# A change to a kernel

A Trainium2 kernel in raw Bass. Each change is traced through the code before it is run; then its result is given, and at the end why.

## The inputs

From the reference program:

~~~python
D_MODEL = 1024
BATCH = 1
SEQ = 128
DEPTH = 2
DEC_BATCH = 1
DEC_SEQ = 128
PAST_LEN = 128
GRID_W = 64
N_EVEN = (DEPTH + 1) // 2
N_ODD = DEPTH // 2
MLA_HEADS = 8
QK_NOPE = 64
QK_ROPE = 32
QK_HEAD = QK_NOPE + QK_ROPE
V_HEAD = 64
Q_LORA = 256
KV_LORA = 128
ROPE_THETA = 10000.0
MLA_WIDTH = MLA_HEADS * V_HEAD
SC_GROUPS = 8
SC_WIDTH = D_MODEL // 2
SC_KERNEL = 3
IN0_WIDTH = Q_LORA + KV_LORA + QK_ROPE + 3 * SC_WIDTH
IN0_SPLITS = (Q_LORA, Q_LORA + KV_LORA, Q_LORA + KV_LORA + QK_ROPE,
              Q_LORA + KV_LORA + QK_ROPE + SC_WIDTH, Q_LORA + KV_LORA + QK_ROPE + 2 * SC_WIDTH)
CONF_KERNEL = 31
D_FF = 2816
N_EXPERTS = 8
TOP_K = 2
D_FF_EXPERT = 3584
Q_BLOCK = 128
EPS = 1e-6
kernel_name = "hybrid_mla_shortconv_conformer_moe_dit_step"
~~~

The reference program's inputs, by name, type and shape:

~~~text
x_prompt: float32 [1, 128, 1024]
x_sample: float32 [1, 128, 1024]
cache_ckv: float32 [1, 1, 128, 128]
cache_kpe: float32 [1, 1, 128, 32]
c: float32 [1, 1024]
c_ctx: float32 [1024]
ada_w: float32 [2, 1024, 6144]
ada_b: float32 [2, 6144]
norm_mix: float32 [2, 1024]
norm_ffn: float32 [2, 1024]
w_in: float32 [1, 1024, 1952]
q_a_norm: float32 [1, 256]
w_qb: float32 [1, 256, 768]
kv_a_norm: float32 [1, 128]
w_kvb: float32 [1, 128, 1024]
q_norm: float32 [1, 96]
k_norm: float32 [1, 96]
w_sc: float32 [1, 3, 512]
w_o: float32 [1, 1024, 1024]
ffn_gu: float32 [1, 1024, 5632]
ffn_down: float32 [1, 2816, 1024]
conv_pw1: float32 [1, 1024, 2048]
conv_pw1_b: float32 [1, 2048]
conv_dw: float32 [1, 31, 1024]
conv_dw_b: float32 [1, 1024]
conv_ln_g: float32 [1, 1024]
conv_ln_b: float32 [1, 1024]
conv_pw2: float32 [1, 1024, 1024]
conv_pw2_b: float32 [1, 1024]
router: float32 [1, 1024, 8]
moe_gu: float32 [1, 8, 1024, 7168]
moe_down: float32 [1, 8, 3584, 1024]
~~~

## The kernel

This version passes the check below. Parts that the changes do not touch are left out, as marked.

~~~python
import concourse.bass as bass
from concourse import mybir
from contextlib import ExitStack
F32 = mybir.dt.float32
F32R = mybir.dt.float32r
I32 = mybir.dt.int32
ALU = mybir.AluOpType
ACT = mybir.ActivationFunctionType
AX = mybir.AxisListType.X
P = 128
D = 1024
KT = D // P
KH = KT // 2
TILES = 2
TOK = TILES * P
HEADS, NOPE, ROPE, VH = 8, 64, 32, 64
QK = NOPE + ROPE
Q_LORA, KV_LORA = 256, 128
SC = 512
SCC = SC // P
TAPS = 31
PAD = TAPS // 2
D_FF, D_FFE, EXPERTS = 2816, 3584, 8
UNIT = 256
UC = UNIT // P
EPS = 1e-6
SCALE = float(QK) ** -0.5
# ... lines 28 to 34 stand in the diff
C_ID, C_BEFORE, C_ONES, C_IOTA = 0, P, 2 * P, 3 * P
C_COS = 4 * P
C_SIN = C_COS + ROPE
C_SEL = C_SIN + ROPE
C_END = C_SEL + 2 * GC
COLS = {}
_c = 0
for _name, _n in (("cond", 2 * KT), ("gain", 4 * KT), ("ada_b", 12 * KT), ("pw1_b", 2 * KT), ("pw2_b", KT), ("dw_b", KT), ("ln_g", KT),
                  ("ln_b", KT), ("w_sc", 3 * SCC), ("q_a", 2), ("kv_a", 1), ("head_gain", 4), ("rope_gain", 4 * ROPE),
                  ("taps", TAPS * KT), ("router", KT * EXPERTS)):
# ... lines 45 to 51 stand in the diff
KSS_C = HSS_C + 5 * HEADS
MAX_C = KSS_C + 4
SUM_C = MAX_C + 2 * HEADS
INV_C = SUM_C + 2 * HEADS
def ffn_stream(units):
    out = []
    for u in range(units):
        out += [("a", u), ("b", u)]
        if u >= 2:
            out.append(("d", u - 2))
    return out + [("d", units - 2), ("d", units - 1)]
FFN_UNITS = D_FF // UNIT
def plan():
    order = []
    def ada(g, k0, k1):
        order.extend([("ada", g, k) for k in range(k0, k1)])
    ada(0, 0, 5)
    order.append(("win", 0, 0))
# ... lines 70 to 92 left out
    order.extend([("pw2", 0, 0), ("pw2", 0, 1)])
    ada(5, 6, 8)
    order.extend([("pw2", 1, 0), ("pw2", 1, 1)])
    return order
ORDER = plan()
STREAM = {p: n for n, p in enumerate(ORDER)}
DIRECT = [p for p in ORDER if p[0] == "ada"]
SPLIT = [p for p in ORDER if p[0] != "ada"]
NUM = {p: n for n, p in enumerate(SPLIT)}
DNUM = {p: n for n, p in enumerate(DIRECT)}
# ... lines 103 to 106 left out
NUM_E = {p: n for n, p in enumerate(STREAM_E)}
# ... lines 108 to 113 left out
def build(nc, t, outs):
    ctx = ExitStack()
    with ctx:
        def sb(name, shape, dt=F32, where=None):
            return (where or ctx).enter_context(nc.sbuf_tensor(name, shape, dt))
        ring = ExitStack()
        raw = sb("raw", [P, RAWS, PIECE], where=ring)
# ... lines 121 to 124 left out
        hid = sb("hid", [P, KT, TOK])
        hidH = sb("hidH", [P, KT, TOK], F32R)
        hidL = sb("hidL", [P, KT, TOK], F32R)
        ph = ExitStack()
        upH = sb("upH", [P, 2, UC, TOK], F32R, where=ph)
        upL = sb("upL", [P, 2, UC, TOK], F32R, where=ph)
        ph.close()
        ph = ExitStack()
        vTpad = sb("vTpad", [P, SCC, TILES, P + 2], where=ph)
        ph.close()
        sb("up_space", [P, 4 * UC * TOK])
        ph = ExitStack()
        gate = sb("gate", [P, TILES, D], where=ph)
        xrow = sb("xrow", [P, TILES, D], where=ph)
        tokH = sb("tokH", [P, TILES, D], F32R, where=ph)
        tokL = sb("tokL", [P, TILES, D], F32R, where=ph)
        outH = sb("outH", [P, D], F32R, where=ph)
        outL = sb("outL", [P, D], F32R, where=ph)
        eact = sb("eact", [P, 2, UNIT], where=ph)
        pick = sb("pick", [P, TILES, P], where=ph)
        pickR = sb("pickR", [P, TILES, P], F32R, where=ph)
        backR = sb("backR", [P, TILES, P], F32R, where=ph)
        route = sb("route", [P, EXPERTS, 4], where=ph)
        rt = sb("rt", [P, 16, TILES, EXPERTS], where=ph)
        ecol = sb("ecol", [P, 4], where=ph)
        gcol = sb("gcol", [P, 4], where=ph)
        flag = sb("flag", [1, 1], I32, where=ph)
        ph.close()
        ph = ExitStack()
        qT = sb("qT", [QK, TILES, HEADS, P], where=ph)
        kT = sb("kT", [QK, 3, HEADS, P], where=ph)
        work = sb("work", [P, 4 * HEADS * QK], where=ph)
        vals = sb("vals", [P, 3, HEADS, VH], where=ph)
        gbT = sb("gbT", [P, SCC, TOK], where=ph)
        zq = sb("zq", [P, 2, TOK], where=ph)
        zc = sb("zc", [P, 3, P], where=ph)
        zp = sb("zp", [P, TOK], where=ph)
        kpe = sb("kpe", [P, 3, ROPE], where=ph)
        kpe_t = sb("kpe_t", [P, 3, ROPE], where=ph)
        rope_t = sb("rope_t", [P, HEADS, ROPE], where=ph)
        rope_tab = sb("rope_tab", [P, 4, ROPE], where=ph)
        ph.close()
        ph = ExitStack()
        act = sb("act", [P, 2, UC, TOK], where=ph)
        ph.close()
        ph = ExitStack()
        sb("row_space", [P, 2 * TILES * D], where=ph)
        uT = sb("uT", [P, KT, TILES, P + 2 * PAD], where=ph)
# ... lines 173 to 178 stand in the diff
        par = sb("par", [P, NPAR])
        cond = sb("cond", [P, KT, 32])
        mod = sb("mod", [P, 2, 6, KT, 2])
        aff = sb("aff", [P, KT, 2])
        gate_b = sb("gate_b", [P, 512])
        lgT = sb("lgT", [EXPERTS, TOK])
        pw2_gb = sb("pw2_gb", [P, KT, 2])
        ada4 = sb("ada4", [P, 512])
        rd = sb("rd", [P, 4, P])
        small = sb("small", [P, 160])
        gate_d = nc.dram_tensor("gate_rows", (TILES, D), F32).ap()
        bank = ctx.enter_context(nc.psum_tensor("bank", [P, 8, 512], F32))
        ident = const[:, C_ID:C_ID + P]
        ones = const[:, C_ONES:C_ONES + P]
        hid4 = hid[:, :, :].rearrange("p k (t n) -> p k t n", t=TILES)
        xhat = hid[:, :, :].rearrange("p k n -> p (k n)").rearrange("p (t d) -> p t d", t=TILES)
        heads_raw = work[:, 0:2 * HEADS * QK].rearrange("p (s h d) -> p s h d", s=2, h=HEADS)
        heads_sq = work[:, 2 * HEADS * QK:4 * HEADS * QK].rearrange("p (s h d) -> p s h d", s=2, h=HEADS)
        prob_c = work[:, 0:HEADS * P].rearrange("p (h n) -> p h n", h=HEADS)
        prob_l = work[:, HEADS * P:3 * HEADS * P].rearrange("p (h n) -> p h n", h=HEADS)
        probT = hid[:, 0:4, :].rearrange("p k n -> p (k n)").rearrange("p (g m n) -> p g m n", g=2, m=4)
        gcT = hid[:, 0:SCC, :]
        slotH, slotL = hidH[:, :, 0:P], hidL[:, :, 0:P]
        def pcol(name, shape=None):
            v = par[:, COLS[name][0]:COLS[name][1]]
            return v if shape is None else v.rearrange("p (a b) -> p a b", a=shape[0])
        taps = pcol("taps")
        router_w = pcol("router", (KT, EXPERTS))
        sems = {}
        def S(name):
            if name not in sems:
                sems[name] = ctx.enter_context(nc.semaphore(name))
            return sems[name]
# ... lines 212 to 214 left out
            def mark(self, ins, name):
                ins.then_inc(S(name), 1)
                self.n[name] = self.n.get(name, 0) + 1
                return self.n[name]
# ... lines 219 to 255 left out
        def _(sp):
            def load(n, piece):
# ... lines 258 to 266 left out
                if kind in ("ffn", "pw1") and piece[1] != "d":
                    w, ff = (t["ffn_gu"][0], D_FF) if kind == "ffn" else (t["conv_pw1"][0], D)
                    dst = w_slot(raw, slot, (KH, 2, UNIT))
                    g, u = gu_parts(w, ff, piece[2], "ab".index(piece[1]))
                    sp.dma_start(dst[:, :, 0, :], g).then_inc(arrived, 16)
                    sp.dma_start(dst[:, :, 1, :], u).then_inc(arrived, 16)
                    return
                if kind == "ffn":
                    dst = w_slot(raw, slot, (UC, D))
                    src = t["ffn_down"][0].rearrange("(u c p) n -> u p c n", p=P, c=UC)[piece[2]]
                elif kind == "ada":
                    (l, q), k = divmod(piece[1], 3), piece[2]
                    dst = raw[:, slot, :]
                    src = t["ada_w"][l][k * P:(k + 1) * P, q * GROUP:(q + 1) * GROUP]
                elif kind == "win":
                    dst = w_slot(raw, slot, (KH, SC))
                    src = col_part(t["w_in"][0], piece[2], W_CHUNK[piece[1]], SC)
                elif kind == "qb":
                    dst = w_slot(raw, slot, (2, HEADS * QK))
                    src = t["w_qb"][0].rearrange("(k p) n -> p k n", p=P)
                elif kind == "kvb":
                    dst = w_slot(raw, slot, (1, D))
                    src = t["w_kvb"][0].rearrange("(k p) n -> p k n", p=P)
                else:
                    w = t["w_o"][0] if kind == "wo" else t["conv_pw2"][0]
                    dst = w_slot(raw, slot, (KH, 512))
                    src = col_part(w, piece[2], piece[1] * 512, 512)
                sp.dma_start(dst, src).then_inc(arrived, 16)
            for n, piece in enumerate(ORDER):
# ... lines 296 to 318 left out
            def write_out(passes):
                for i, (h, tt) in enumerate([(h, tt) for h in range(2) for tt in range(TILES)]):
# ... lines 321 to 342 left out
        @block.gpsimd
        def _(pool):
            st = Steps(pool)
            st.do(pool.memset(small[:, 0:8], -0.5), "exponent")
            def inverse_root(c0, cw):
                pool.wait_ge(S("ms_ready"), st.n.get("rstd_ready", 0) + 1)
                st.mark(pool.tensor_tensor(small[:, c0:c0 + cw], small[:, c0:c0 + cw], small[:, 0:cw], ALU.pow),
                        "rstd_ready")
            inverse_root(NORM_C, 2)
            inverse_root(LAT_C, 4)
            pool.wait_ge(S("ckv_ready"), 1)
            pool.dma_start(outs[2], zc[:, 0, :]).then_inc(S("state_out"), 16)
            pool.dma_start(outs[3], zp[0:ROPE, 0:P]).then_inc(S("state_out"), 16)
            for i in range(5):
                inverse_root(HEAD_C + HEADS * i, HEADS)
            inverse_root(NORM_C, 2)
            inverse_root(NORM_C, 2)
            for half, p0 in enumerate((64, 96)):
                src = t["ada_b"][1:2, 5 * D + half * 512:5 * D + (half + 1) * 512]
                for tt in range(TILES):
                    pool.dma_start(gate_b[p0 + tt:p0 + tt + 1, :], src).then_inc(S("gate_bias"), 16)
            b0 = COLS["pw2_b"][0]
            pool.wait_ge(S("ada_out"), 10)
            st.do(pool.tensor_tensor(pw2_gb[:, :, :], mod[:, 1, 2], par[:, b0:b0 + KT].unsqueeze(2).to_broadcast(
                [P, KT, 2]), ALU.mult), "pw2_bias")
            pool.wait_ge(S("residual"), 8)
            st.mark(pool.tensor_tensor(
# ... lines 370 to 375 stand in the diff
            for half, p0 in enumerate((64, 96)):
                pool.dma_start(gate_d[:, half * 512:(half + 1) * 512], gate_b[p0:p0 + TILES, :]).then_inc(S("gate_kept"), 16)
            pool.wait_ge(S("gate_kept"), 32)
            for tt in range(TILES):
                pool.dma_start(gate[:, tt, :], gate_d[tt:tt + 1, :].partition_broadcast(P)).then_inc(S("gate_in"), 16)
            pool.wait_ge(S("state_out"), 32)
        @block.scalar
        def _(a):
            st = Steps(a)
            a.dma_start(par[:, :], t["params"]).then_inc(S("par_in"), 16)
            a.dma_start(const[:, :], t["table"]).then_inc(S("const_in"), 16)
            for h in range(2):
                a.dma_start(xT[:, h * KH:(h + 1) * KH, :], t["x"][:, h * KH:(h + 1) * KH, :]).then_inc(S(f"x_in{h}"), 16)
            a.dma_start(zc[:, 2, :], t["cache_ckv"]).then_inc(S("cache_in"), 16)
            a.dma_start(kpe[:, 2, :], t["cache_kpe"]).then_inc(S("cache_in"), 16)
            def high_part(n, w=PIECE):
                m = STREAM[SPLIT[n]]
                a.wait_ge(S(f"raw_in{m % RAWS}"), arrived_value(m))
                if n >= SPLITS:
                    a.wait_ge(S("piece_used"), n - SPLITS + 1)
                a.activation(high[:, n % SPLITS, 0:w], raw[:, m % RAWS, 0:w], ACT.Copy).then_inc(S("high_ready"), 1)
            def named(*piece):
                high_part(NUM[piece], width(piece))
            def square_pair(i, p):
# ... lines 400 to 403 left out
                st.mark(a.activation(hid[:, 2 * p:2 * p + 2, :], xT[:, 2 * p:2 * p + 2, :], ACT.Square), "sq")
            def modulate_latents(i, k):
# ... lines 406 to 408 left out
                st.mark(a.activation(hid4[:, k, 1, :], hid4[:, k, 1, :], ACT.Identity,
                                     bias=mod[:, l, 3 * w, k, 1:2], scale=aff[:, k, 1:2]), "hid_lat")
            def hidden_high(i, k):
                a.wait_ge(S("hid_ctx"), KT * i + k + 1)
                a.wait_ge(S("hid_lat"), KT * i + k + 1)
                st.mark(a.activation(hidH[:, k, :], hid[:, k, :], ACT.Copy), "n_high")
# ... lines 415 to 435 left out
            st.mark(a.activation(cat(zq[:, :, :]), bank[:, 0, :], ACT.Copy), "z_out")
            st.mark(a.activation(cat(zc[:, 0:2, :]), bank[:, 1, 0:TOK], ACT.Copy), "z_out")
            st.mark(a.activation(zp[0:ROPE, :], bank[0:ROPE, 1, TOK:2 * TOK], ACT.Copy), "z_out")
            named("win", 2, 1)
            a.wait_ge(S("qlat_ready"), 2)
            st.mark(a.activation(upH[:, 0, :, :], zq[:, :, :], ACT.Copy), "lat_high")
            a.wait_ge(S("ckv_ready"), 1)
            a.wait_ge(S("cache_in"), 32)
            st.mark(a.activation(cat(upH[:, 1, :, :])[:, 0:3 * P], cat(zc[:, :, :]), ACT.Copy), "lat_high")
            named("qb")
            product(a, "win", 2, 1)
            for h in range(2):
                st.mark(a.activation(cat(gcT[:, 2 * h:2 * h + 2, :]), bank[:, 4 + h, :], ACT.Copy), "gc_ready")
# ... lines 449 to 470 left out
            def values_out(j):
# ... lines 472 to 475 left out
                st.mark(a.activation(vals[:, j], kv_heads(j)[:, :, NOPE:], ACT.Copy), "vals_ready")
            def head_transposes_out(i):
                dst = qT[:, i] if i < 2 else kT[:, i - 2]
                g = COLS["head_gain"][0] + (0, 1, 2, 3, 2)[i]
                for half in range(2):
                    a.wait_ge(S("heads_T"), 2 * i + half + 1)
                    st.mark(a.activation(cat(dst[:, half * 4:half * 4 + 4, :]), bank[0:QK, 7, :], ACT.Copy,
                                         scale=par[0:QK, g:g + 1]), "heads_out")
# ... lines 484 to 501 left out
            for h in range(HEADS):
                st.mark(a.activation(prob_c[:, h, :], bank[:, h // 4, (h % 4) * P:(h % 4 + 1) * P], ACT.Exp,
                                     bias=small[:, MAX_C + h:MAX_C + h + 1], scale=SCALE,
                                     accum_out=small[:, SUM_C + h:SUM_C + h + 1]), "exp_c")
            a.wait_ge(S("max_ready"), 2)
            for h in range(HEADS):
                m, s = MAX_C + HEADS + h, SUM_C + HEADS + h
                st.mark(a.activation(prob_l[:, h, :], bank[:, 2 + h // 2, (h % 2) * 256:(h % 2 + 1) * 256], ACT.Exp,
                                     bias=small[:, m:m + 1], scale=SCALE, accum_out=small[:, s:s + 1]), "exp_l")
            def probabilities_out(g):
# ... lines 512 to 514 left out
                st.mark(a.activation(cat(probT[:, g % 2]), bank[:, 4 + g % 2, :], ACT.Copy), "probT_ready")
# ... lines 516 to 519 left out
            for h in range(2):
                st.mark(a.activation(cat(gbT[:, 2 * h:2 * h + 2, :]), bank[:, h, :], ACT.Copy), "gb_ready")
# ... lines 522 to 524 left out
            st.mark(a.activation(hidH[:, 4:8, :], hid[:, 4:8, :], ACT.Copy), "sc_high")
# ... lines 526 to 528 left out
            for tt in range(TILES):
                a.wait_ge(S("pv_group"), 2 if tt == 0 else 6)
                st.mark(a.activation(hidH[:, 0:4, tt * P:(tt + 1) * P],
                                     bank[:, 2 + tt, :].rearrange("p (c n) -> p c n", c=4), ACT.Copy), "at_high")
# ... lines 533 to 540 left out
            def ffn_high(i0, i1):
                for piece in FFN_STREAM[i0:i1]:
                    named(*piece)
            ffn_high(2, 3)
            for u in range(FFN_UNITS):
# ... lines 546 to 552 left out
                if u >= 2:
                    product(a, "ffn", "d", u - 2)
                st.mark(a.activation(cat(upH[:, u % 2]), cat(act[:, u % 2]), ACT.Copy), "ffn_high")
                if u == 0:
                    ffn_high(3, 5)
            named("pw1", "a", 0)
            named("pw1", "b", 0)
            for p in range(4):
                square_pair(2, p)
            modulate_split(2, {})
            def glu_gate(u):
                b0 = 2 - 2 * (u % 2)
                product(a, "pw1", "b", u)
                if u:
                    a.wait_ge(S("glu_ready"), UC * u)
                for c in range(UC):
                    k = u * UC + c
                    b = COLS["pw1_b"][0] + KT + k
# ... lines 571 to 596 stand in the diff
            named("pw2", 1, 0)
            for p in range(4):
                a.wait_ge(S("ln_scaled"), p + 1)
                for k in (2 * p, 2 * p + 1):
                    g, b = COLS["ln_g"][0] + k, COLS["ln_b"][0] + k
                    st.mark(a.activation(hid[:, k, :], hid[:, k, :], ACT.Silu, bias=par[:, b:b + 1],
                                         scale=par[:, g:g + 1]), "ln_silu")
                for k in (2 * p, 2 * p + 1):
                    a.wait_ge(S("ln_silu"), k + 1)
                    st.mark(a.activation(hidH[:, k, :], hid[:, k, :], ACT.Copy), "ln_high")
            named("pw2", 1, 1)
            def first_expert(kind, u):
                i = NUM_E[(kind, u)]
                n, m = N_DENSE + i, N_SPLIT + i
                a.wait_ge(S(f"raw_in{n % RAWS}"), expert_value(N_DENSE, i)[0])
                a.wait_ge(S("piece_used"), m - SPLITS + 1)
                a.activation(high[:, m % SPLITS, :], raw[:, n % RAWS, :], ACT.Copy).then_inc(S("high_ready"), 1)
            first_expert("a", 0)
# ... lines 615 to 621 left out
            st.mark(a.activation(lgT[:, :], bank[0:EXPERTS, 6, 0:TOK], ACT.Copy), "logits_out")
            for tt in range(TILES):
                a.wait_ge(S("tok_T"), tt + 1)
                st.mark(a.activation(tokH[:, tt, :], cat(bank[:, 2 * tt:2 * tt + 2, :]), ACT.Copy), "tok_high")
            a.wait_ge(S("x_T"), 1)
            st.mark(a.activation(xrow[:, 0, :], cat(bank[:, 4:6, :]), ACT.Copy), "x_row")
            a.wait_ge(S("top2_diff"), 1)
            st.mark(a.activation(small[:, 2:4], small[:, 0:2], ACT.Exp), "top2_exp")
            def experts(first, split, passes):
                ge = passes * EXPERTS
                def picked(e):
                    a.wait_ge(S("pick_ready"), e + (ge + 1))
                    a.activation(pickR[:, :, :], pick[:, :, :], ACT.Copy).then_inc(S("pickR_ready"), 1)
                def gather_out(e):
                    for part, dst in enumerate((slotH, slotL)):
                        for kh in range(2):
                            i = 2 * part + kh
                            a.wait_ge(S("gathered"), e * 4 + (4 * ge + i + 1))
                            a.activation(dst[:, kh * KH:(kh + 1) * KH, :],
                                         bank[:, (6, 0)[part] + kh, :].rearrange("p (k n) -> p k n", k=KH),
                                         ACT.Copy).then_inc(S("slot_ready"), 1)
                def part(e, kind, u):
# ... lines 644 to 648 left out
                    a.activation(high[:, m % SPLITS, :], raw[:, n % RAWS, :], ACT.Copy).then_inc(S("high_ready"), 1)
# ... lines 650 to 652 left out
                def act_high(e, w):
# ... lines 654 to 656 left out
                    a.activation(upH[:, w % 2, :, 0:P], bank[:, 2 + w % 2, 0:UNIT].rearrange(
                        "p (c n) -> p c n", c=UC), ACT.Copy).then_inc(S("e_high"), 1)
                def parts(e, i0, i1, last=True):
                    for i in range(i0, i1):
# ... lines 661 to 664 left out
                def body(e, last):
                    for u in range(1, UNITS_E):
# ... lines 667 to 669 left out
                        if u == 5:
                            a.wait_ge(S("back_T"), e + (ge + 1))
                            a.activation(cat(backR[:, :, :]), bank[:, 6, 0:TILES * P], ACT.Copy).then_inc(
# ... lines 673 to 680 left out
                    for h in range(2):
                        a.wait_ge(S("piece_used"), e * PER_E + (split + PER_E))
                        a.activation(outH[:, h * 512:(h + 1) * 512], bank[:, 4 + h, :], ACT.Copy).then_inc(
# ... lines 684 to 690 left out
                if not passes:
                    a.wait_ge(S("x_T"), 2)
                    st.mark(a.activation(xrow[:, 1, :], cat(bank[:, 4:6, :]), ACT.Copy), "x_row")
# ... lines 694 to 706 left out
        def _(v):
# ... lines 708 to 712 left out
            def named(*piece):
                low_part(NUM[piece], width(piece))
            def tile_sums(b, c0):
                return bank[:, b, c0:c0 + 2 * TILES].rearrange("p (t c) -> p t c", c=2)[:, :, 0]
            def root_mean(src, n):
                st.mark(v.tensor_scalar(small[:, NORM_C:NORM_C + TILES], src, 1.0 / n, EPS, ALU.mult, ALU.add),
                        "ms_ready")
            def spread(c0, n, roots):
                v.wait_ge(S("rstd_ready"), roots)
                for i in range(n):
                    st.mark(v.tensor_scalar(rd[:, i, :], ident, small[:, c0 + i:c0 + i + 1], None, ALU.mult), "rd_ready")
# ... lines 724 to 729 left out
            def scaled(i, p):
                v.wait_ge(S("bc_ready"), (1, 3, 4, 6)[i])
                st.mark(v.tensor_tensor(hid[:, 2 * p:2 * p + 2, :], xT[:, 2 * p:2 * p + 2, :],
                                        bank[:, 7, TOK:2 * TOK].unsqueeze(1).to_broadcast([P, 2, TOK]), ALU.mult),
                        "t_ready")
            def gain_scale(i):
                l, w = i // 2, i % 2
                g0 = COLS["gain"][0] + i * KT
                g = par[:, g0:g0 + KT].unsqueeze(2).to_broadcast([P, KT, 2])
                st.do(v.scalar_tensor_tensor(aff[:, :, :], mod[:, l, 3 * w + 1], 1.0, g, ALU.add, ALU.mult),
                      "aff_ready")
            def modulate_context(i, k):
                l, w = i // 2, i % 2
                v.wait_ge(S("t_ready"), 4 * i + k // 2 + 1)
                st.mark(v.tensor_scalar(hid4[:, k, 0, :], hid4[:, k, 0, :], aff[:, k, 0:1], mod[:, l, 3 * w, k, 0:1],
                                        ALU.mult, ALU.add), "hid_ctx")
            def hidden_low(i, k):
                v.wait_ge(S("n_high"), KT * i + k + 1)
                st.mark(v.tensor_tensor(hidL[:, k, :], hid[:, k, :], hidH[:, k, :].bitcast(F32), ALU.subtract),
# ... lines 749 to 766 left out
            def mod_out(g):
# ... lines 768 to 770 left out
                for w in range(2):
                    b0 = COLS["ada_b"][0] + (6 * l + 2 * q + w) * KT
                    bias = par[:, b0:b0 + KT].rearrange("p (h j) -> p h j", h=2).unsqueeze(3).to_broadcast([P, 2, 4, 2])
                    dst = mod[:, l, 2 * q + w].rearrange("p (h j) c -> p h j c", h=2)
                    st.do(v.tensor_tensor(dst, src[:, 2 * w:2 * w + 2], bias, ALU.add), "ada_out")
            def pair_done(i, p):
                marks = {(0, 0): 1, (0, 2): 2, (1, 0): 3, (1, 1): 4, (1, 2): 5, (2, 0): 6, (2, 2): 7}
                ends = {(0, 1): ("wo", 0, 0), (0, 3): ("wo", 1, 0), (1, 3): ("ffn", "d", FFN_UNITS - 1),
                        (2, 1): ("pw2", 0, 1), (2, 3): ("pw2", 1, 1)}
# ... lines 780 to 783 left out
            def squares_added(i, p):
                v.wait_ge(S("sq"), 4 * i + p + 1)
                st.do(v.tensor_tensor(hid[:, 0:2, :], hid[:, 0:2, :], hid[:, 2 * p:2 * p + 2, :], ALU.add),
                      "sq_added")
            def residual(i):
                l, vec = ((0, 2), (0, 5), (1, 2))[i]
                for p in range(4):
# ... lines 791 to 793 left out
                    for m in (2 * p, 2 * p + 1):
                        b, c0 = pw2_bank(m) if i == 2 else wide_bank(m)
                        for tt in range(TILES):
                            xs = xT[:, m, tt * P:(tt + 1) * P]
                            last = m % 2 and tt == TILES - 1
                            st.mark(v.scalar_tensor_tensor(xs, bank[:, b, c0 + tt * P:c0 + (tt + 1) * P],
                                                           mod[:, l, vec, m, tt:tt + 1], xs, ALU.mult, ALU.add),
# ... lines 801 to 823 left out
            st.mark(v.tensor_scalar(small[:, LAT_C:LAT_C + 2], tile_sums(7, 0), 1.0 / Q_LORA, EPS, ALU.mult, ALU.add),
                    "lat_part")
            st.mark(v.tensor_scalar(small[:, LAT_C + 2:LAT_C + 4], tile_sums(7, 4), 1.0 / KV_LORA, EPS, ALU.mult,
                                    ALU.add), "ms_ready")
# ... lines 828 to 830 left out
            for c in range(2):
                g = COLS["q_a"][0] + c
                st.mark(v.scalar_tensor_tensor(zq[:, c, :], zq[:, c, :], par[:, g:g + 1], bank[:, 7, 0:TOK], ALU.mult,
                                               ALU.mult), "qlat_ready")
            g = COLS["kv_a"][0]
            st.mark(v.scalar_tensor_tensor(cat(zc[:, 0:2, :]), cat(zc[:, 0:2, :]), par[:, g:g + 1],
# ... lines 837 to 850 left out
            st.do(v.tensor_reduce(small[:, KSS_C:KSS_C + 3], kpe_t[:, :, :], AX, ALU.add), "kpe_part")
            st.do(v.tensor_scalar(small[:, KSS_C:KSS_C + 3], small[:, KSS_C:KSS_C + 3], QK * EPS, None, ALU.add),
                  "kpe_part")
            def rotated(dst, tmp, src, cos, sin, split):
# ... lines 855 to 857 left out
                st.mark(v.tensor_tensor(dst, src, cos, ALU.mult), "rope_part")
# ... lines 859 to 864 left out
            st.do(v.tensor_tensor(kpe_t[:, 1, :], kpe_t[:, 1, :], kpe_t[:, 0, :], ALU.add), "kpe_part")
# ... lines 866 to 868 left out
            def heads_mean(i):
                v.wait_ge(S("heads_sq"), i + 1)
                ss = small[:, HSS_C + HEADS * i:HSS_C + HEADS * (i + 1)]
                st.do(v.tensor_reduce(ss, heads_sq[:, i % 2] if i < 2 else heads_sq[:, i % 2, :, 0:NOPE], AX, ALU.add),
                      "heads_red")
                if i < 2:
                    st.mark(v.tensor_scalar(roots(i), ss, 1.0 / QK, EPS, ALU.mult, ALU.add), "ms_ready")
                else:
                    c = KSS_C + i - 2
                    st.mark(v.tensor_scalar(roots(i), ss, small[:, c:c + 1], 1.0 / QK, ALU.add, ALU.mult), "ms_ready")
            def heads_norm(i):
# ... lines 880 to 883 left out
                if i < 2:
# ... lines 885 to 889 left out
                    if i:
# ... lines 891 to 906 left out
                        st.do(v.tensor_tensor(pe_in, pe_in, rope_t[:, :, :], ALU.add), "heads_normed")
# ... lines 908 to 958 left out
            for j in range(3):
                for c in range(SCC):
                    w0 = COLS["w_sc"][0] + j * SCC + c
                    src, dst = vTpad[:, c, :, j:j + P], hid4[:, 4 + c, :, :]
                    if j == 0:
                        st.mark(v.tensor_scalar(dst, src, par[:, w0:w0 + 1], None, ALU.mult), "sc_part")
                    else:
                        v.wait_ge(S("sc_part"), st.n["sc_part"] + 1 - SCC)
                        st.mark(v.scalar_tensor_tensor(dst, src, par[:, w0:w0 + 1], dst, ALU.mult, ALU.add), "sc_part")
# ... lines 968 to 971 left out
            st.do(v.tensor_tensor(hid[:, 4:8, :], hid[:, 4:8, :], gbT[:, :, :], ALU.mult), "sc_gated")
            v.wait_ge(S("sc_high"), 1)
            st.mark(v.tensor_tensor(hidL[:, 4:8, :], hid[:, 4:8, :], hidH[:, 4:8, :].bitcast(F32), ALU.subtract),
# ... lines 975 to 992 left out
            def ffn_low(i0, i1):
                for piece in FFN_STREAM[i0:i1]:
# ... lines 995 to 1019 left out
            st.do(v.memset(uT[:, :, :, 0:PAD], 0.0), "pads")
            st.do(v.memset(uT[:, :, :, PAD + P:], 0.0), "pads")
            def glu(u):
                b0 = 2 - 2 * (u % 2)
                v.wait_ge(S("sg_ready"), UC * (u + 1))
                for c in range(UC):
                    k = u * UC + c
                    b = COLS["pw1_b"][0] + k
                    st.mark(v.scalar_tensor_tensor(
                        uT[:, k, :, PAD:PAD + P],
                        bank[:, b0, c * TOK:(c + 1) * TOK].rearrange("p (t n) -> p t n", t=TILES), par[:, b:b + 1],
                        sg[:, c], ALU.add, ALU.mult), "glu_ready")
                v.wait_ge(S("glu_ready"), UC * (u + 1))
            def conv_taps(ks, j0, j1):
                for j in range(j0, j1):
                    for k in ks:
                        dst = hid4[:, k, :, :]
                        src = uT[:, k, :, j:j + P]
                        w = taps[:, j * KT + k:j * KT + k + 1]
                        if j == 0:
                            b = COLS["dw_b"][0] + k
                            st.mark(v.tensor_scalar(dst, src, w, par[:, b:b + 1], ALU.mult, ALU.add), "conv_part")
                        else:
                            v.wait_ge(S("conv_part"), st.n["conv_part"] + 1 - len(ks))
                            st.mark(v.scalar_tensor_tensor(dst, src, w, dst, ALU.mult, ALU.add), "conv_part")
            named("pw1", "a", 1)
            named("pw1", "b", 1)
            named("pw1", "a", 2)
            glu(0)
            conv_taps((0, 1), 0, 8)
            named("pw1", "b", 2)
            named("pw1", "a", 3)
            glu(1)
            conv_taps((0, 1), 8, 16)
            named("pw1", "b", 3)
            glu(2)
# ... lines 1056 to 1069 stand in the diff
                st.mark(v.scalar_tensor_tensor(hid[:, k, :], bank[:, 7, 0:TOK], -1.0 / D, hid[:, k, :], ALU.mult,
                                               ALU.add), "centred")
            v.wait_ge(S("ln_ssum"), 1)
            root_mean(tile_sums(4, 0), D)
            rows_out(5)
            spread(NORM_C, TILES, 10)
            v.wait_ge(S("bc_ready"), 5)
            for p in range(4):
                st.mark(v.tensor_tensor(hid[:, 2 * p:2 * p + 2, :], hid[:, 2 * p:2 * p + 2, :],
                                        bank[:, 5, 0:TOK].unsqueeze(1).to_broadcast([P, 2, TOK]), ALU.mult), "ln_scaled")
            for k in range(KT):
                v.wait_ge(S("ln_high"), k + 1)
                st.mark(v.tensor_tensor(hidL[:, k, :], hid[:, k, :], hidH[:, k, :].bitcast(F32), ALU.subtract), "ln_low")
            def gate_row():
                v.wait_ge(S("ada4_ready"), 6)
                v.wait_ge(S("gate_bias"), 64)
                for p0 in (64, 96):
                    st.mark(v.tensor_tensor(gate_b[p0:p0 + 2, :], gate_b[p0:p0 + 2, :], ada4[p0:p0 + 2, :], ALU.add),
                            "gate_row")
            mod_out(5)
            named("pw2", 1, 0)
            named("pw2", 1, 1)
# ... lines 1092 to 1113 left out
            def first_of_max(logits, c_max, c_idx, out):
                st.do(v.tensor_reduce(small[:, c_max:c_max + TILES], r(logits), AX, ALU.max), "route_part")
                st.do(v.tensor_tensor(r(EQ), r(logits), wide(c_max), ALU.is_equal), "route_part")
                st.do(v.scalar_tensor_tensor(r(EQ), r(EQ), -float(EXPERTS), iota8, ALU.mult, ALU.add), "route_part")
                st.do(v.tensor_reduce(small[:, c_idx:c_idx + TILES], r(EQ), AX, ALU.min), "route_part")
                st.do(v.tensor_scalar(small[:, c_idx:c_idx + TILES], small[:, c_idx:c_idx + TILES],
                                      float(EXPERTS), None, ALU.add), "route_part")
# ... lines 1121 to 1125 left out
            st.do(v.scalar_tensor_tensor(r(LG2), r(MASK1), -3.0e38, r(LG), ALU.mult, ALU.add), "route_part")
            first_of_max(LG2, 10, 12, MASK2)
            st.do(v.tensor_tensor(r(M), r(MASK1), r(MASK2), ALU.add), "chosen")
# ... lines 1129 to 1131 left out
            st.do(v.scalar_tensor_tensor(r(POS), pos, 1.0, r(M), ALU.add, ALU.mult), "route_part")
            st.do(v.tensor_scalar(route[:, 0:EXPERTS, 0:2].rearrange("p e t -> p t e"), r(POS), -1.0, None, ALU.add),
                  "route_part")
            st.do(v.tensor_reduce(small[:, 14:15], bank[:, 6, 16:16 + EXPERTS], AX, ALU.max), "slots_read")
            def gate_values():
                v.wait_ge(S("top2_exp"), 1)
                st.do(v.tensor_scalar(small[:, 4:6], small[:, 2:4], 1.0, None, ALU.add), "route_part")
# ... lines 1139 to 1142 left out
                st.do(v.tensor_tensor(r(G), r(MASK1), r(MASK2), ALU.add), "route_part")
# ... lines 1144 to 1153 left out
            def experts(first, split, passes):
                ge = passes * EXPERTS
                def pick_of(e):
# ... lines 1157 to 1161 left out
                    v.tensor_scalar(ecol[:, 0:2], ecol[:, 0:2], -float(passes * P), None, ALU.add).then_inc(
# ... lines 1163 to 1184 left out
                def parts(e, i0, i1, last=True):
                    for i in range(i0, i1):
# ... lines 1187 to 1190 left out
                def body(e, last):
# ... lines 1192 to 1214 left out
                    for h in range(2):
                        for tt in range(TILES):
# ... lines 1217 to 1220 left out
                            if last:
# ... lines 1222 to 1224 left out
                                v.tensor_tensor(xs, xs, ys, ALU.add).then_inc(S("y_ready"), 1)
                            else:
                                v.scalar_tensor_tensor(ys, bank[:, 4 + h + 2 * tt, :], gcol[:, 2 + tt:3 + tt], ys, ALU.mult,
                                                       ALU.add).then_inc(S("y_part"), 1)
                    v.wait_ge(S("y_part"), e * 4 + (4 * ge + 5))
                def earlier_experts(passes, step):
# ... lines 1231 to 1238 left out
                    else:
                        st.do(v.tensor_tensor(xrow[:, tt, :], xrow[:, tt, :], xhat[:, tt, :], ALU.add), "y_gated")
# ... lines 1241 to 1258 left out
        def _(pe):
# ... lines 1260 to 1270 left out
            def ada_piece(g, k):
                m = STREAM[("ada", g, k)]
                pe.wait_ge(S(f"raw_in{m % RAWS}"), arrived_value(m))
                if k == 0 and g:
                    pe.wait_ge(S("ada_out"), 2 * g)
                for c in range(GC):
                    last = pe.matmul(bank[32 * c:32 * c + 32, 6, :], cond[:, k, :],
                                     raw[:, m % RAWS, c * 512:(c + 1) * 512], start=k == 0, stop=k == KT - 1)
                last.then_inc(S("direct_used"), 1)
# ... lines 1280 to 1290 left out
            def norm_sum(i, p):
# ... lines 1292 to 1294 left out
                for k in ((0, 1) if p == 2 else (6, 7)):
                    ins = tile_sums(hid[:, k, :], 7, 0, k == 0, k == KT - 1)
# ... lines 1297 to 1327 left out
            ada_piece(0, 0)
            ada_piece(0, 1)
            pe.wait_ge(S("const_in"), 16)
            ada_piece(0, 2)
            norm_sum(0, 2)
            norm_sum(0, 3)
            ada_piece(0, 3)
            broadcast(bank[:, 7, TOK:2 * TOK], TILES, 2)
            for k in range(4, KT):
                ada_piece(0, k)
# ... lines 1338 to 1353 left out
            for tt in range(TILES):
                last = pe.transpose(bank[:, 1, tt * ROPE:(tt + 1) * ROPE], zp[0:ROPE, tt * P:(tt + 1) * P],
                                    ident[0:ROPE, 0:ROPE])
            st.mark(last, "kpe_T")
            for k in range(3):
                ada_piece(1, k)
# ... lines 1360 to 1391 left out
            def heads_transposed(i):
                pe.wait_ge(S("heads_normed"), i + 1)
                for half in range(2):
                    if i or half:
                        pe.wait_ge(S("heads_out"), 2 * i + half)
                    for h in range(4):
                        last = pe.transpose(bank[0:QK, 7, h * P:(h + 1) * P], heads_raw[:, i % 2, 4 * half + h, :],
                                            ident)
                    st.mark(last, "heads_T")
            keys_values(0)
            ada_piece(1, 3)
            ada_piece(1, 4)
            ada_piece(1, 5)
            heads_transposed(0)
            keys_values(1)
            ada_piece(1, 6)
            heads_transposed(1)
            keys_values(2)
            ada_piece(1, 7)
# ... lines 1411 to 1424 left out
            for h in range(HEADS):
                for j, src in enumerate((2, 1)):
# ... lines 1427 to 1430 left out
            for k in range(5):
                ada_piece(2, k)
            pe.wait_ge(S("exp_c"), HEADS)
            chunk(("win", 1, 0), 0, pairs_of(0), None, False, {}, 0)
            def prob_T(g):
# ... lines 1436 to 1440 left out
                for m in range(4):
# ... lines 1442 to 1446 left out
                    last = pe.transpose(bank[:, 4 + g % 2, m * P:(m + 1) * P], src, ident)
# ... lines 1448 to 1475 left out
            ada_piece(2, 5)
# ... lines 1477 to 1479 left out
            ada_piece(2, 6)
            ada_piece(2, 7)
# ... lines 1482 to 1484 left out
            ada_piece(3, 0)
            broadcast(bank[:, 7, TOK:2 * TOK], TILES, 8)
            ada_piece(3, 1)
# ... lines 1488 to 1517 left out
            for u in range(FFN_UNITS):
# ... lines 1519 to 1522 left out
                if u:
                    ffn_down(u - 1, ())
                    if u <= 6:
                        ada_piece(3, u + 1)
                    if u == 8:
                        ada_sum(3)
            ffn_down(FFN_UNITS - 1, (1, 3, 5))
            ada_piece(4, 0)
            norm_sum(2, 2)
            ada_piece(4, 1)
            norm_sum(2, 3)
            ada_piece(4, 2)
            broadcast(bank[:, 7, TOK:2 * TOK], TILES, 10)
            ada_piece(4, 3)
            ada_piece(4, 4)
            for u in range(4):
                if u >= 2:
                    pe.wait_ge(S("glu_ready"), UC * (u - 1))
                unit_product(("pw1", "a", u), 0, 2 - 2 * (u % 2), None if u else split_ready(2))
# ... lines 1542 to 1574 stand in the diff
                pe.wait_ge(S("ln_sq"), k + 1)
                last = tile_sums(sq[:, k, :], 4, 0, k == 0, k == KT - 1)
            st.mark(last, "ln_ssum")
            broadcast(bank[:, 5, 0:TOK], TILES, 12)
            ada_sum(5)
            def pw2_out(h):
                return lambda m: pw2_bank(4 * h + m)
            def ln_rows(kk):
                pe.wait_ge(S("ln_low"), kk + 1)
            chunk(("pw2", 0, 0), 0, pw2_out(0), ln_rows, False, {}, 0)
            for kk in range(KH, KT):
                ln_rows(kk)
            chunk(("pw2", 0, 1), 4, pw2_out(0), None, True, {(1, KH - 1): "out_pair"}, 0)
            chunk(("pw2", 1, 0), 0, pw2_out(1), None, False, {}, 0)
            chunk(("pw2", 1, 1), 4, pw2_out(1), None, True, {(1, KH - 1): "out_pair"}, 0)
            norm_sum(3, 2)
            norm_sum(3, 3)
            broadcast(bank[:, 7, TOK:2 * TOK], TILES, 14)
            for k in range(KT):
                pe.wait_ge(S("hid_ctx"), 3 * KT + k + 1)
                pe.wait_ge(S("hid_lat"), 3 * KT + k + 1)
                last = pe.matmul(bank[0:EXPERTS, 6, 0:TOK], router_w[:, k, :], hid[:, k, :], start=k == 0,
# ... lines 1597 to 1599 left out
            for tt in range(TILES):
                last = pe.transpose(bank[:, 7, tt * EXPERTS:(tt + 1) * EXPERTS], lgT[:, tt * P:(tt + 1) * P],
                                    ident[0:EXPERTS, 0:EXPERTS])
            st.mark(last, "logits")
            for tt in range(TILES):
                for k in range(KT):
                    last = pe.transpose(bank[:, 2 * tt + k // 4, (k % 4) * P:(k % 4 + 1) * P],
                                        hid[:, k, tt * P:(tt + 1) * P], ident)
                st.mark(last, "tok_T")
            def x_transposed(tt):
                if tt:
                    pe.wait_ge(S("x_row"), tt)
                for k in range(KT):
                    last = pe.transpose(bank[:, 4 + k // 4, (k % 4) * P:(k % 4 + 1) * P],
                                        xT[:, k, tt * P:(tt + 1) * P], ident)
# ... lines 1615 to 1626 left out
            def experts(first, split, passes):
                ge = passes * EXPERTS
                def gather(e):
                    pe.wait_ge(S("pickR_ready"), e + (ge + 1))
                    for part, src in enumerate((tokH, tokL)):
# ... lines 1632 to 1643 left out
                def gate_up(e, u):
                    for kh, kind in enumerate("ab"):
# ... lines 1646 to 1656 left out
                def e_T(e, u):
# ... lines 1658 to 1660 left out
                    for c in range(UC):
                        last = pe.transpose(bank[:, 2 + u % 2, c * P:(c + 1) * P],
                                            eact[:, u % 2, c * P:(c + 1) * P], ident)
# ... lines 1664 to 1675 left out
                def body(e, last_expert):
                    for u in range(1, UNITS_E):
# ... lines 1678 to 1683 left out
                        if u == 3:
                            for tt in range(TILES):
                                last = pe.transpose(bank[:, 6, tt * P:(tt + 1) * P], pick[:, tt, :], ident)
# ... lines 1687 to 1720 left out
def constants():
# ... lines 1722 to 1731 left out
    for axis, pos in enumerate((i // grid_w, i % grid_w)):
# ... lines 1733 to 1745 left out
def parameters(inp):
    import numpy as np
    p = np.zeros((P, NPAR), np.float32)
    def put(name, v):
        c0, c1 = COLS[name]
# ... lines 1751 to 1757 left out
    put("dw_b", columns(inp["conv_dw_b"][0]))
# ... lines 1759 to 1773 left out
    put("taps", columns(inp["conv_dw"][0]))
    put("router", np.asarray(inp["router"][0], dtype=np.float32).reshape(KT, P, EXPERTS).transpose(1, 0, 2).reshape(P, -1))
    return p
def expert_pieces(gu, down):
    import numpy as np
    out = np.empty((EXPERTS, PER_E, P, PIECE), np.float32)
    for i, (kind, u) in enumerate(STREAM_E):
        if kind == "d":
            v = down[:, u * UNIT:(u + 1) * UNIT].reshape(EXPERTS, UC, P, D).transpose(0, 2, 1, 3)
        else:
            rows = gu[:, "ab".index(kind) * KH * P:("ab".index(kind) + 1) * KH * P].reshape(EXPERTS, KH, P, 2, D_FFE)
# ... lines 1785 to 1787 left out
def kernel(**inputs):
# ... lines 1789 to 1803 left out
    outs = [nc.dram_tensor(f"out{i}", s, F32, kind="ExternalOutput").ap() for i, s in enumerate(shapes)]
# ... lines 1805 to 1808 left out
~~~

## The check

Each version is built for the chip and then run in the instruction-level simulator with its race detector on. The run must end, and the outputs must be finite and agree with the reference within bounds. A version can fail by a data race, a semaphore race, a deadlock, NaN or inf, wrong values, a read of memory that it has not written, or a refusal by the build. The simulator fills memory that was never written with NaN and refuses most reads of bytes that still belong to an earlier tile.

## Change 1, to the kernel above

~~~diff
--- before.py
+++ after.py
@@ -28,7 +28,8 @@
 Z0 = Q_LORA + KV_LORA + ROPE
 RAWS = 7
 SPLITS = 6
-DIAGS = 6
+DIAGS = 12
+PRODS = 4
 PIECE = 2048
 GROUP = 2048
 GC = GROUP // 512
@@ -45,7 +46,11 @@
     COLS[_name] = (_c, _c + _n)
     _c += _n
 NPAR = _c
-DVE_TILES = 5
+DVE_TILES = 4
+SHARED = 9
+POOL_TILES = (4, 5)
+PRODUCTS = [(k, j) for j in range(SHARED, TAPS) for k in POOL_TILES]
+PE_TAPS = [(5, j) for j in range(SHARED)] + [(k, j) for k in (6, 7) for j in range(TAPS)]
 PHASE = 12480
 NORM_C, LAT_C, HEAD_C = 8, 10, 16
 HSS_C = HEAD_C + 5 * HEADS
@@ -173,6 +178,8 @@
         sg = sb("sg", [P, UC, TILES, P], where=ph)
         sq = sb("sq", [P, KT, TOK], where=ph)
         diag = sb("diag", [P, DIAGS, P], where=ph)
+        prod = sb("prod", [P, PRODS, TOK], where=ph)
+        pool_part = sb("pool_part", [P, len(POOL_TILES), TOK], where=ph)
         ph.close()
         sb("phase_space", [P, PHASE])
         const = sb("const", [P, C_END])
@@ -370,6 +377,13 @@
                 xT[:, :, :].rearrange("p k (t n) -> p (k t) n", t=TILES),
                 xT[:, :, :].rearrange("p k (t n) -> p (k t) n", t=TILES),
                 cat(pw2_gb[:, :, :]).unsqueeze(2).to_broadcast([P, KT * TILES, P]), ALU.add), "x_biased")
+            for i in range(2, len(PRODUCTS)):
+                half = PRODUCTS[i][0] - POOL_TILES[0]
+                pool.wait_ge(S("product_ready"), i + 1)
+                if i >= 4:
+                    pool.wait_ge(S("product_added"), i - 3)
+                st.mark(pool.tensor_tensor(pool_part[:, half, :], pool_part[:, half, :], prod[:, i % PRODS, :], ALU.add),
+                        "product_added")
             inverse_root(NORM_C, 2)
             inverse_root(NORM_C, 2)
             pool.wait_ge(S("gate_row"), 2)
@@ -571,26 +585,45 @@
                     st.mark(a.activation(sg[:, c].rearrange("p t n -> p (t n)"), bank[:, b0 + 1, c * TOK:(c + 1) * TOK],
                                          ACT.Sigmoid, bias=par[:, b:b + 1]), "sg_ready")
             def conv_out(k):
-                a.wait_ge(S("tap_used"), (k - DVE_TILES + 1) * TAPS)
+                a.wait_ge(S("tap_used"), PE_TAPS.index((k, TAPS - 1)) + 1)
                 b = COLS["dw_b"][0] + k
                 st.mark(a.activation(hid[:, k, :], bank[:, 4 + k % 2, 0:TOK], ACT.Identity,
                                      bias=par[:, b:b + 1]), "conv_pe_ready")
+            def diagonals(i0, i1):
+                for i in range(i0, min(i1, len(PE_TAPS))):
+                    k, j = PE_TAPS[i]
+                    if i >= DIAGS:
+                        a.wait_ge(S("tap_used"), i - DIAGS + 1)
+                    st.mark(a.activation(diag[:, i % DIAGS, :], ident, ACT.Copy,
+                                         scale=taps[:, j * KT + k:j * KT + k + 1]), "diag_ready")
+            def products(i0, i1):
+                for i in range(i0, min(i1, len(PRODUCTS))):
+                    k, j = PRODUCTS[i]
+                    a.wait_ge(S("glu_ready"), k + 1)
+                    half = k - POOL_TILES[0]
+                    if i >= PRODS + 2:
+                        a.wait_ge(S("product_added"), i - PRODS - 1)
+                    dst = pool_part[:, half, :] if i < 2 else prod[:, i % PRODS, :]
+                    st.mark(a.activation(dst.rearrange("p (t n) -> p t n", t=TILES), uT[:, k, :, j:j + P], ACT.Copy,
+                                         scale=taps[:, j * KT + k:j * KT + k + 1]), "product_ready")
             for u in range(4):
                 if u < 3:
                     named("pw1", "a", u + 1)
                     named("pw1", "b", u + 1)
+                if u == 2:
+                    diagonals(0, DIAGS)
+                if u == 3:
+                    products(0, 12)
                 glu_gate(u)
-            for k in range(DVE_TILES, KT):
-                for j in range(TAPS):
-                    i = (k - DVE_TILES) * TAPS + j
-                    if i >= DIAGS:
-                        a.wait_ge(S("tap_used"), i - DIAGS + 1)
-                    st.mark(a.activation(diag[:, i % DIAGS, :], ident, ACT.Copy,
-                                         scale=taps[:, j * KT + k:j * KT + k + 1]), "diag_ready")
-                if k > DVE_TILES:
-                    conv_out(k - 1)
-                    named("pw2", 0, k - DVE_TILES - 1)
-            conv_out(KT - 1)
+            for n in range(16):
+                diagonals(DIAGS + 2 * n, DIAGS + 2 * n + 2)
+                products(12 + 2 * n, 14 + 2 * n)
+                if n == 8:
+                    named("pw2", 0, 0)
+            diagonals(DIAGS + 32, len(PE_TAPS))
+            conv_out(6)
+            named("pw2", 0, 1)
+            conv_out(7)
             for k in range(KT):
                 a.wait_ge(S("centred"), k + 1)
                 st.mark(a.activation(sq[:, k, :], hid[:, k, :], ACT.Square), "ln_sq")
@@ -1056,14 +1089,21 @@
             conv_taps((0, 1), 16, 26)
             glu(3)
             conv_taps((0, 1), 26, TAPS)
-            rest = tuple(range(2, DVE_TILES))
-            conv_taps(rest, 0, 8)
+            conv_taps((2, 3, 4), 0, 5)
             rows_out(4)
-            conv_taps(rest, 8, 11)
+            conv_taps((2, 3, 4), 5, SHARED)
             mod_out(4)
-            conv_taps(rest, 11, 25)
+            conv_taps((2, 3), SHARED, 23)
             named("pw2", 0, 0)
-            conv_taps(rest, 25, TAPS)
+            conv_taps((2, 3), 23, TAPS)
+            v.wait_ge(S("conv_part"), st.n["conv_part"])
+            v.wait_ge(S("product_added"), len(PRODUCTS) - 3)
+            st.mark(v.tensor_tensor(hid[:, 4, :], hid[:, 4, :], pool_part[:, 0, :], ALU.add), "conv_part")
+            v.wait_ge(S("product_added"), len(PRODUCTS) - 2)
+            v.wait_ge(S("tap_used"), SHARED)
+            b = COLS["dw_b"][0] + 5
+            st.mark(v.scalar_tensor_tensor(hid[:, 5, :], bank[:, 2, 0:TOK], par[:, b:b + 1], pool_part[:, 1, :], ALU.add,
+                                           ALU.add), "conv_part")
             named("pw2", 0, 1)
             v.wait_ge(S("ln_sum"), 1)
             for k in range(KT):
@@ -1542,33 +1582,31 @@
                 unit_product(("pw1", "b", u), 4, 2 - 2 * (u % 2), None if u else split_ready(2))
                 if u:
                     ada_piece(4, 4 + u)
-            def conv_taps(k, j0, j1):
-                if j0 == 0:
-                    pe.wait_ge(S("glu_ready"), k + 1)
-                    if k >= DVE_TILES + 2:
-                        pe.wait_ge(S("conv_pe_ready"), k - DVE_TILES - 1)
-                for j in range(j0, j1):
-                    i = (k - DVE_TILES) * TAPS + j
+            def conv_taps(i0, i1):
+                for i in range(i0, i1):
+                    k, j = PE_TAPS[i]
+                    if i == 0 or PE_TAPS[i - 1][0] != k:
+                        pe.wait_ge(S("glu_ready"), k + 1)
                     pe.wait_ge(S("diag_ready"), i + 1)
-                    st.mark(pe.matmul(bank[:, 4 + k % 2, 0:TOK].rearrange("p (t n) -> p t n", t=TILES),
-                                      diag[:, i % DIAGS, :], uT[:, k, :, j:j + P], start=j == 0, stop=j == TAPS - 1),
+                    last = SHARED - 1 if k == 5 else TAPS - 1
+                    st.mark(pe.matmul(bank[:, 2 if k == 5 else 4 + k % 2, 0:TOK].rearrange("p (t n) -> p t n", t=TILES),
+                                      diag[:, i % DIAGS, :], uT[:, k, :, j:j + P], start=j == 0, stop=j == last),
                             "tap_used")
             def ln_sums(ks, first, last):
                 for k in ks:
                     ins = pe.matmul(bank[:, 7, 0:TOK], ones, hid[:, k, :], start=first and k == ks[0],
                                     stop=last and k == ks[-1])
                 return ins
-            cuts = [(k, j) for k in range(DVE_TILES, KT) for j in range(0, TAPS, 6)]
-            for i, (k, j) in enumerate(cuts):
-                conv_taps(k, j, min(j + 6, TAPS))
-                if i == 5:
+            for n, i in enumerate(range(0, len(PE_TAPS), 6)):
+                conv_taps(i, min(i + 6, len(PE_TAPS)))
+                if n == 4:
                     ada_sum(4)
-                if i >= 6 and i < 12:
-                    ada_piece(5, i - 6)
-            pe.wait_ge(S("conv_part"), DVE_TILES * TAPS)
-            ln_sums(tuple(range(DVE_TILES)), True, False)
-            pe.wait_ge(S("conv_pe_ready"), KT - DVE_TILES)
-            st.mark(ln_sums(tuple(range(DVE_TILES, KT)), False, True), "ln_sum")
+                if n >= 5 and n < 11:
+                    ada_piece(5, n - 5)
+            pe.wait_ge(S("conv_part"), DVE_TILES * TAPS + SHARED + 2)
+            ln_sums(tuple(range(6)), True, False)
+            pe.wait_ge(S("conv_pe_ready"), 2)
+            st.mark(ln_sums((6, 7), False, True), "ln_sum")
             ada_piece(5, 6)
             ada_piece(5, 7)
             for k in range(KT):
~~~

### Trace

1. Hunks in order.
 - Constants: `DIAGS` 6→12, new `PRODS = 4`.
 - `DVE_TILES` 5→4, `SHARED = 9`, `POOL_TILES`, and the lists `PRODUCTS` and `PE_TAPS`.
 - Buffers: `diag` grows; `prod` and `pool_part` join the `sg`/`sq` phase.
 - GpSimd: a new add loop after `x_biased`, on `product_ready`, `product_added`, `pool_part` and `prod`.
 - ScalarE: `diagonals` and `products` replace the diagonal loop, interleaved with `glu_gate`; `conv_out` now serves k = 6, 7.
 - VectorE: taps recut, two closing adds into `hid[:, 4]` and `hid[:, 5]`, the latter reading PSUM bank 2.
 - TensorE: flat list of taps, k = 5 in bank 2, new counts before the LN sums.

2. Lists. `PRODUCTS` has 22 taps × 2 tiles = 44 entries: i = 0 is (4, 9), i = 1 is (5, 9), i = 42 is (4, 30), i = 43 is (5, 30). `PE_TAPS` has 9 + 62 = 71 entries. Tile 4 gets taps 0–8 on VectorE and 9–30 as products. Tile 5 gets taps 0–8 on TensorE and the rest as products. Each tap is covered once.

3. Space, in floats per partition: `row_space` 4096, `uT` 8·2·158 = 2528, `sg` 512, `sq` 2048, `diag` 1536, `prod` 1024, `pool_part` 512. The total is 12256 against `PHASE = 12480`, so the phase still fits, 896 bytes under the reserve.

4. Do the new buffers alias something still in use? By the same sums, `prod` covers 10720–11744 and `pool_part` 11744–12256. In the attention phase `zc` starts at 11264 and `zp` at 11648. GpSimd's output DMAs read `zc[:, 0, :]` (11264–11392) and `zp[0:ROPE, 0:P]` (11648–11776) and signal `state_out`. The printed wait for 32 on it is GpSimd's last line. `prod` slot 2 (11232–11488) overlaps the first read, slot 3 and `pool_part[0]` the second. Whether an omitted line on another engine waits for `state_out` earlier is not visible, so a race here is possible but not established.

5. Ring of `prod`. ScalarE writes i = 0, 1 straight into `pool_part`, and i = 2, 3, 4, 5 into slots 2, 3, 0, 1 without a wait on GpSimd. From i = 6 it runs `a.wait_ge(S("product_added"), i - PRODS - 1)`, which is ≥ 1 at i = 6. GpSimd's i-th add raises `product_added` to i − 1, so the reader of slot 2 (i = 2) gives exactly 1. At i = 43 the wait is 38, the count made by i = 39, the previous user of slot 3. The counting holds. GpSimd's own chain wait `i - 3` covers the add at i − 2 on the same half, which meets the lack of ordering between instructions.

6. Can GpSimd reach its loop when i = 6 is issued? Its queue is in program order, and before the loop stand `pool.wait_ge(S("ada_out"), 10)`, then `pw2_bias`, then `pool.wait_ge(S("residual"), 8)` and `x_biased`. `mod_out(g)` marks `"ada_out"` twice (`for w in range(2)`), so 10 needs five calls, g = 0 to 4. This agrees with TensorE's `pe.wait_ge(S("ada_out"), 2 * g)` and with the use of `mod[:, 1, 2]`, which is l = 1, q = 1, so g = 4. The fifth call is VectorE's `mod_out(4)`.

7. Where is `mod_out(4)`? On VectorE the order is `glu(2)`, taps, `glu(3)`, `conv_taps((0, 1), 26, TAPS)`, `conv_taps((2, 3, 4), 0, 5)`, `rows_out(4)`, `conv_taps((2, 3, 4), 5, SHARED)`, `mod_out(4)`. So it comes after `glu(3)`, and that begins with `v.wait_ge(S("sg_ready"), UC * (u + 1))`, that is 8.

8. Who brings `sg_ready` to 8? `glu_gate(u)` on ScalarE marks it twice per u, so the last two come from `glu_gate(3)`. The loop by hand:
 - u = 0 and u = 1: two named pieces each, then the gate.
 - u = 2: the pieces, `diagonals(0, 12)` with no `tap_used` wait since i < 12, then the gate; `sg_ready` is 6.
 - u = 3: `products(0, 12)` stands before `glu_gate(3)`.

 In that call i = 0 to 5 wait only for `glu_ready` 5 or 6, which `glu(2)` supplies. At i = 6 ScalarE waits for `product_added` ≥ 1.

9. The cycle closes. ScalarE at i = 6 needs GpSimd's first add. GpSimd is held at `ada_out` ≥ 10. VectorE's `mod_out(4)` is behind `glu(3)`. `glu(3)` needs `sg_ready` 8 from `glu_gate(3)`, behind i = 6 in ScalarE's stream. Could another instruction raise `product_added`? Only the GpSimd loop marks it, and it starts after the held wait. The Trainium skill's "PSUM — Partial Sum Buffer" page calls the ScalarE, VectorE and GpSimdE queues strict FIFO, so none can step past its wait. TensorE also stops: `ada_sum(4)` comes after 30 conv taps, but `diagonals` beyond 12 are behind the same wait. No schedule avoids this.

10. Remaining counts. VectorE marks `conv_part` 62 + 27 + 44 + 2 = 135, and TensorE waits for 4·31 + 9 + 2 = 135. At the cut from three tiles to two, the first wait is 89 + 1 − 2 = 88, and tile 2's last mark was 87; tile 3 waits 89 and its mark was 88. For `hid[:, 4]` the wait is 41, the add at i = 42; for `hid[:, 5]` it is 42, the add at i = 43. These agree.

11. Diagonals and banks. `diagonals` waits `tap_used` ≥ i − 11 for slot i % 12, whose former reader is tap i − 12, the (i − 11)th mark. `conv_out(6)` waits for 9 + 31 = 40, `conv_out(7)` for 71. Bank 2 last held a product of unit u = 2; `glu_ready` 6, awaited before tap 0, follows VectorE's reads of it. Tiles 6 and 7 use banks 4 and 5 once each. Omitted bodies of `ada_sum` and `rows_out` leave their banks unseen. VectorE's closing add has one PSUM input and SBUF ones, and GpSimd's adds touch SBUF only, so the operands are legal.

12. Weighing. The three-engine wait cycle is certain from printed lines. The aliasing of `zc` and `zp` with the new buffers could show as a race slightly earlier, at i = 0 to 3, but depends on lines left out. The forecast is a hang: ScalarE stuck at product 6, GpSimd at `ada_out`, VectorE at `sg_ready`, TensorE starved.

Verdict before the run: it deadlocks (chance of passing: 2 in 100).

### Result

The version failed with a data race.

~~~text
RaceCondition: Single-core race (core 0)
WRITE(pool_part) without proper synchronization with prior op READ(zp) that updates state_out to 32, but this WRITE only waited on state_out >= 0. The prior op is SDMA packets on SWDGE queue 0 (qPoolDynamic) engines 0,1,2,3,4,5,6,7,8,9,10,11,12,13,14,15 (#1 on engine 0).
Prior Instruction I-1104 :  PL DMACopy out=[dt.float32@out3_set:[[128, 32], [1, 128]]] in=[dt.float32@zp_set:[[256, 32], [1, 128]]] queue=qPoolDynamic mode=Copy oob_is_err=True cce_op=AluOpType.bypass single_packet=False ant_dge_precooked=False  update:S[state_out]+=16
Current Instruction I-1784 : ACT Activation wait:S[glu_ready]>=5 out=[dt.float32@pool_part_set:[[512, 128], [1, 256]]] in=[dt.float32@uT_set+1273:[[2528, 128], [158, 2], [1, 128]], 0, dt.float32@par_set+415:[[651, 128], [1, 1]], 0] func=ActivationFunctionType.Copy  update:S[product_ready]++1
~~~

## Trying a fix

Step 4 found it: I-1784, product 0 into `pool_part`, awaits `glu_ready` 5 but not `state_out` 32, which covers I-1104's read of `zp`. ScalarE must wait before product 0. The deadlock of step 9 stands behind the race; `diagonals` 12 to 29 must also precede product 6.

~~~diff
--- before.py
+++ after.py
@@ -614,12 +614,15 @@
                     diagonals(0, DIAGS)
                 if u == 3:
-                    products(0, 12)
+                    a.wait_ge(S("state_out"), 32)
+                    products(0, 6)
                 glu_gate(u)
+            diagonals(DIAGS, 30)
+            products(6, 12)
             for n in range(16):
-                diagonals(DIAGS + 2 * n, DIAGS + 2 * n + 2)
+                diagonals(30 + 2 * n, 32 + 2 * n)
                 products(12 + 2 * n, 14 + 2 * n)
                 if n == 8:
                     named("pw2", 0, 0)
-            diagonals(DIAGS + 32, len(PE_TAPS))
+            diagonals(62, len(PE_TAPS))
             conv_out(6)
             named("pw2", 0, 1)
~~~

The wait for 32 covers both output DMAs before any aliased write. Products 0 to 5 need no add, so `glu_gate(3)` is reached. Thirty diagonals then let TensorE reach `ada_sum(4)`, VectorE `mod_out(4)` and GpSimd its loop before product 6 waits. The diagonals still cover 0 to 70 once each and no space changes. The remaining risk is a left-out wait or bank use in `ada_sum`, `rows_out` or the piece ring; passing is likely. Chance of passing: 79 in 100.

The patched version passed the check.

The run confirms that the kernel passes with both mends together; neither mend was tested alone, and the patched version was not run on a chip. The wait on `state_out` cures the race, and the new order in ScalarE's stream opens the cycle of step 9. All 44 products and 71 diagonals remain. What is given up is issuing products 6 to 11 before `glu_gate(3)`. The forecast names `ada_sum`, `rows_out` and the piece ring as left-out risks; the pass bears none of them out.

## Why change 1 failed

An engine's write over bytes that a DMA reads must be ordered after that DMA's completion, and the checker tests for this order. In the kernel before the change `diag` ended at float 9952, below both `zc` and `zp`, so the addresses kept the convolution phase clear of these reads. The Trainium skill's "DMA: Bandwidth & Descriptors" page says that only the full semaphore count tells that all data landed. For two DMAs that count is 32.

The second fault follows another rule: in-order queues must not wait in a ring. Splitting `products` alone would not have been enough. By their names and places `mod_out(4)` uses what `ada_sum(4)` gives; the body of `ada_sum` and the first lines of `mod_out`'s are left out, so this link is inferred. `ada_sum(4)` comes after 30 conv taps, so diagonals 12 to 29 must then also precede the first product that waits for `product_added`.

A chip has no order between the DMA's read and the new write either, yet the DMA was issued far earlier; whether it would still be reading is unsettled.

The trace in hindsight. Step 4 found the overlap and the late wait, then stopped: "a race here is possible but not established". Step 12 ranked it below the cycle and forecast a hang, and the run reported the race instead. Yet the printed code shows that within `products` the writes of products 0 to 5 wait only for `glu_ready`. It also shows that the old convolution buffers ended at 9952, so ScalarE had no reason at that point to await `state_out`, and that the change adds no such wait. Product 0 comes before the stall at product 6, so the race is met first.

The cycle of steps 6 to 9 follows from the printed waits and stands as a second fault; no run showed it alone. The patched version lacks it: only products 0 to 5, which wait for no add, stand before `glu_gate(3)`, and diagonals 12 to 29 stand before product 6.

The recounts hold: 12256 floats, 135 `conv_part`, 41 and 42 `product_added`.

To carry over. When a phase's buffers grow over another phase's space, compute the float ranges and check that every new write is ordered, by its own engine's wait or through another engine's, after the earlier uses of those bytes, DMA reads included; a wait at the end of the issuing queue orders nothing earlier.
